# A change to a kernel

A Trainium2 kernel in Tile. Each change is traced through the code before it is run; then its result is given, and at the end why.

## The inputs

From the reference program:

~~~python
D_MODEL = 1024
BATCH = 1
SEQ = 1024
DEPTH = 1
MEM_LEN = 256
HG_HEADS = 8
HG_DK = 128
HG_DV = D_MODEL // HG_HEADS
HG_WIDTH = HG_HEADS * HG_DK
HG_VWIDTH = HG_HEADS * HG_DV
HG_CHUNK = 64
SWA_HEADS = 16
SWA_KV_HEADS = 2
SWA_HEAD_DIM = 64
SWA_GROUP = SWA_HEADS // SWA_KV_HEADS
SWA_WIDTH = SWA_HEADS * SWA_HEAD_DIM
SWA_KV_WIDTH = SWA_KV_HEADS * SWA_HEAD_DIM
SWA_WINDOW = 128
SWA_BLOCK = 128
MEM_HEADS = 4
MEM_HEAD_DIM = 256
MEM_WIDTH = MEM_HEADS * MEM_HEAD_DIM
N_BRANCHES = 3
NUM_BUCKETS = 32
MAX_DISTANCE = 128
D_FF = 4 * D_MODEL
LN_EPS = 1e-5
RMS_EPS = 1e-6
IN_SPLITS = (HG_WIDTH, HG_WIDTH, HG_VWIDTH, HG_VWIDTH, SWA_WIDTH, SWA_KV_WIDTH, SWA_KV_WIDTH, MEM_WIDTH, N_BRANCHES * D_MODEL)
IN_COLS = sum(IN_SPLITS)
kernel_name = "hybrid_hgrn2_swa_sink_memory_deepnorm"
_drawn_inputs = setup_inputs
def setup_inputs(seed: int = 0) -> dict:
    key = jax.random.key(seed)
    ks = jax.random.split(key, 18)
    beta = (8.0 * DEPTH) ** -0.25
    def nrm(k, shape, scale):
        return jax.random.normal(k, shape, jnp.float32) * scale
    return {
        "x": nrm(ks[0], (BATCH, SEQ, D_MODEL), 1.0),
        "mem": nrm(ks[1], (BATCH, MEM_LEN, D_MODEL), 1.0),
        "w_in": nrm(ks[2], (DEPTH, D_MODEL, IN_COLS), D_MODEL ** -0.5),
        "lb_logits": nrm(ks[3], (DEPTH + 1, HG_WIDTH), 0.1),
        "hg_norm_gain": 1.0 + nrm(ks[4], (DEPTH, HG_VWIDTH), 0.02),
        "swa_sinks": nrm(ks[5], (DEPTH, SWA_HEADS), 0.5),
        "rel_bias": nrm(ks[6], (NUM_BUCKETS, SWA_HEADS), 0.5),
        "w_mem_kv": nrm(ks[7], (DEPTH, D_MODEL, 2 * MEM_WIDTH), D_MODEL ** -0.5),
        "w_branch_hg": nrm(ks[8], (DEPTH, HG_VWIDTH, D_MODEL), HG_VWIDTH ** -0.5),
        "w_branch_swa": nrm(ks[9], (DEPTH, SWA_WIDTH, D_MODEL), SWA_WIDTH ** -0.5),
        "w_branch_mem": nrm(ks[10], (DEPTH, MEM_WIDTH, D_MODEL), MEM_WIDTH ** -0.5),
        "w_out": nrm(ks[11], (DEPTH, D_MODEL, D_MODEL), (D_MODEL ** -0.5) * beta),
        "ln1_g": 1.0 + nrm(ks[12], (DEPTH, D_MODEL), 0.02),
        "ln1_b": nrm(ks[13], (DEPTH, D_MODEL), 0.02),
        "w_up": nrm(ks[14], (DEPTH, D_MODEL, D_FF), D_MODEL ** -0.5),
        "w_down": nrm(ks[15], (DEPTH, D_FF, D_MODEL), (D_FF ** -0.5) * beta),
        "ln2_g": 1.0 + nrm(ks[16], (DEPTH, D_MODEL), 0.02),
        "ln2_b": nrm(ks[17], (DEPTH, D_MODEL), 0.02),
    }
def setup_inputs(seed=0):
    import zlib
    import numpy as np
    out = dict(_drawn_inputs(seed))
    spreads = {}
    factors = {'lb_logits': 3.799,
     'hg_norm_gain': 112.722,
     'swa_sinks': 200.0,
     'rel_bias': 22.088,
     'ln1_g': 2.775,
     'ln2_g': 23.324,
     'ln2_b': 23.481,
     'mem': 2.985,
     'w_mem_kv': 2.921,
     'w_branch_mem': 2.878,
     'ln1_b': 6.719,
     'w_branch_swa': 8.0}
    for name, (base, spread) in spreads.items():
        noise = np.random.default_rng([zlib.crc32(name.encode()), seed]).standard_normal(out[name].shape)
        drawn = base * np.exp(spread * noise) if base else spread * noise
        out[name] = __import__('jax').numpy.asarray(drawn.astype(out[name].dtype))
    for name, factor in factors.items():
        out[name] = (out[name] * factor).astype(out[name].dtype)
    return out
~~~

## The kernel

This version passes the check below. Parts that the changes do not touch are left out, as marked.

~~~python
import math
from contextlib import ExitStack
import concourse.bass as bass
import concourse.tile as tile
from concourse import mybir
from concourse._compat import with_exitstack
F32 = mybir.dt.float32
F32R = mybir.dt.float32r
I32 = mybir.dt.int32
AF = mybir.ActivationFunctionType
ALU = mybir.AluOpType
AX = mybir.AxisListType
P = 128
D = 1024
S = 1024
NK = D // P
TH = 512
NH = S // TH
NQ = TH // P
MEM = 256
NEG = -3.0e38
ALPHA = 2.0 ** 0.25
# ... lines 23 to 29 stand in the diff
    nc = tc.nc
    sb = ctx.enter_context(tc.tile_pool(name="sb", bufs=1))
    ps = ctx.enter_context(tc.tile_pool(name="ps", bufs=1, space=bass.MemoryType.PSUM))
    dr = ctx.enter_context(tc.tile_pool(name="dr", bufs=1, space=bass.MemoryType.DRAM))
    uid = [0]
    def nm(s):
        uid[0] += 1
        return f"{s}_{uid[0]}"
    BUFS = {"X": 2, "O": 2, "MG": 2, "BT": 2, "T": 4, "W": 4, "R": 4, "S": 2, "G": 4, "sm": 24}
    PB = {"z": 3, "s": 3, "t": 2}
    def st(tag, shape, dt=F32):
        return sb.tile(shape, dt, tag=tag, name=nm(tag), bufs=BUFS[tag])
    def const(name, shape, dt=F32):
        return sb.tile(shape, dt, tag="c_" + name, name=name, bufs=1)
    def pt(tag):
        return ps.tile([P, 512], F32, tag=tag, name=nm("p" + tag), bufs=PB[tag])
    def mm(o, l, r, start, stop, more=False):
        nc.tensor.matmul(o, lhsT=l, rhs=r, start=start, stop=stop, skip_group_check=more)
# ... lines 48 to 55 left out
    def split(hi, lo, src, lo_eng=None, hi_copy=None):
        (hi_copy or nc.scalar.copy)(hi, src)
        (lo_eng or nc.gpsimd).tensor_tensor(out=lo, in0=src, in1=f32(hi), op=ALU.subtract)
    def weight(src, lo_eng=None, hi_copy=None):
        raw = st("R", [P, 1024])
        nc.sync.dma_start(raw, src)
# ... lines 62 to 67 stand in the diff
        split(dst_hi, dst_lo, raw, lo_eng, hi_copy)
    def evict_split(hi, lo, src, scale=None):
        if scale is None:
            nc.scalar.copy(hi, src)
            nc.vector.tensor_tensor(out=lo, in0=src, in1=f32(hi), op=ALU.subtract)
        else:
            nc.scalar.activation(hi, src, AF.Copy, scale=scale)
            nc.vector.scalar_tensor_tensor(out=lo, in0=src, scalar=scale, in1=f32(hi), op0=ALU.mult,
                                           op1=ALU.subtract)
    def zt(src, xh, xl, o=None):
        w = weight(src)
        if o is None:
            o = pt("z")
        for k in range(NK):
            wh = w[:, 0, k * P:(k + 1) * P]
            wl = w[:, 1, k * P:(k + 1) * P]
            mm(o, wh, xh[:, k, :], k == 0, False)
            mm(o, wh, xl[:, k, :], False, False)
            mm(o, wl, xh[:, k, :], False, k == NK - 1)
        return o
    def zn(o, w, c, lh, ll):
        for n in range(4):
            ov = o[n // 2].rearrange("p (b c) -> p b c", b=2)[:, n % 2, :]
            ts = slice(n * P, (n + 1) * P)
            for k in range(4):
                rh, rl = w[:, 0, k * 256:(k + 1) * 256], w[:, 1, k * 256:(k + 1) * 256]
                mm(ov, lh[:, k, ts], rh, c == 0 and k == 0 and n % 2 == 0, False)
                mm(ov, lh[:, k, ts], rl, False, False)
                mm(ov, ll[:, k, ts], rh, False, c == 1 and n % 2 == 1 and k == 3)
    cst = const("cst", [P, 424])
    ident, causal, sinks = cst[:, 0:128], cst[:, 128:256], cst[:, 256:272]
# ... lines 99 to 105 stand in the diff
    nc.vector.memset(reset, 1.0)
    nc.vector.memset(reset.rearrange("p (c t) -> p c t", t=64)[:, :, 0:1], 0.0)
    at = const("at", [P, 4, P])
    nc.gpsimd.memset(at, 0.0)
    state = const("state", [P, 8, P])
    carry = const("carry", [P, 3, P], F32R)
    vv = const("vv", [P, 5, P])
    lb = const("lbv", [P, 8])
    c1 = const("c1", [P, 8])
    gainh = const("gainh", [P, 8])
    d_bias = dr.tile([16, 256], F32, name="d_bias")
    d_mkv = dr.tile([4, P, 1024], F32, name="d_mkv")
    d_h1 = dr.tile([8, P, 1024], F32, name="d_h1")
# ... lines 119 to 128 stand in the diff
    wraw = st("R", [P, 1024])
    mraw = st("MG", [P, 8, MEM])
    mraw = [mraw[:, 0:4], mraw[:, 4:8]]
    wfirst = st("W", [P, 2, 1024], F32R)
    for g in range(2):
        ws = slice(512 * g, 512 * g + 512)
        for u in range(2):
            us = slice(2 * u, 2 * u + 2)
            if u == 1:
                nc.sync.dma_start(wraw[:, ws], a["w_mk"][0][:, ws])
            nc.sync.dma_start(mraw[g][:, us], msrc[:, 4 * g + 2 * u:4 * g + 2 * u + 2, :])
# ... lines 140 to 146 stand in the diff
            w = wfirst if h == j == 0 else weight(a["w_mk"][2 * h + j], nc.vector)
            o = pt("z")
            for k in range(NK):
                wh = w[:, 0, k * P:(k + 1) * P]
                wl = w[:, 1, k * P:(k + 1) * P]
                xh, xl = mh[k // 4][:, k % 4, :], ml[k // 4][:, k % 4, :]
                mm(o[:, :MEM], wh, xh, k == 0, False)
                mm(o[:, :MEM], wh, xl, False, False)
                mm(o[:, :MEM], wl, xh, False, k == NK - 1)
            nc.scalar.copy(kv[:, j, :], o[:, :MEM])
        o = pt("s")
        ov = o.rearrange("p (b c) -> p b c", b=2)
        for c in range(2):
            w = weight(a["w_mv"][2 * h + c], nc.gpsimd if c and h else nc.vector)
            for b in range(2):
                for k in range(4):
# ... lines 163 to 166 left out
                    mm(ov[:, b, :], lh, rh, c == 0 and b == 0 and k == 0, False)
                    mm(ov[:, b, :], lh, rl, False, False)
                    mm(ov[:, b, :], ll, rh, False, c == 1 and b == 1 and k == 3)
        nc.vector.tensor_copy(kv[:, 2:4, :], ov)
        nc.sync.dma_start(d_mkv[h], kv.rearrange("p a b -> p (a b)"))
        if h == 0:
            nc.sync.dma_start(bcon, a["bcon"])
            nc.sync.dma_start(cst, a["cst"])
        if h == 2:
            pb = pt("t")
            mm(pb[:16, :256], bcon[:, 0:16], bcon[:, 16:272], True, True)
# ... lines 178 to 187 stand in the diff
    nc.vector.tensor_tensor(out=t2, in0=lbl[:, 1, :], in1=t0, op=ALU.subtract)
    nc.scalar.activation(t1, t1, AF.Exp)
    nc.scalar.activation(t2, t2, AF.Exp)
    nc.vector.tensor_tensor(out=t3, in0=t1, in1=t2, op=ALU.add)
    nc.vector.reciprocal(t3, t3)
    nc.vector.tensor_tensor(out=lb, in0=t1, in1=t3, op=ALU.mult)
# ... lines 194 to 199 stand in the diff
        pr = st("S", [P, 4, P])
        pm = strict.bitcast(I32).unsqueeze(1).broadcast_to([P, 2, P])
        def scores():
            mx, sm_, dn = small(4), small(4), small(4)
            ovs = [pt("s").rearrange("p (t s) -> p t s", t=2) for _ in range(2)]
            if first:
                for i in range(2):
                    nc.vector.memset(ovs[i][:, :, 0:P], NEG)
            for t in range(2):
                qs, ks = slice(n * P, (n + 1) * P), slice(n * P + s0, n * P + 256)
                for i in range(2):
                    mm(ovs[i][:, t, s0:], q[:, t, i, qs], kk[:, i, ks], True, False)
# ... lines 212 to 214 left out
            for i in range(2):
                nc.vector.copy_predicated(ovs[i][:, :, P:], pm, ovs[i][:, :, 0:P])
                for t in range(2):
                    j = 2 * t + i
                    jj = 4 * tp + j
                    nc.vector.tensor_tensor_reduce(
                        out=pr[:, j, :], in0=ovs[i][:, t, P:], in1=bt[:, jj, ::-1],
                        scale=1.0, scalar=sinks[:, jj:jj + 1], op0=ALU.add, op1=ALU.max,
                        accum_out=mx[:, j:j + 1])
            nc.vector.tensor_tensor(out=dn, in0=sinks[:, 4 * tp:4 * tp + 4], in1=mx, op=ALU.subtract)
            nc.vector.tensor_scalar(out=mx, in0=mx, scalar1=-1.0, scalar2=None, op0=ALU.mult)
            for j in range(4):
                nc.scalar.activation(pr[:, j, :], pr[:, j, :], AF.Exp, bias=mx[:, j:j + 1],
                                     accum_out=sm_[:, j:j + 1])
# ... lines 229 to 237 stand in the diff
                for t in range(2):
                    c = (i * 2 + t) * P
                    nc.tensor.transpose(o[:, c:c + P], pr[:, 2 * t + i, :], ident)
            nc.vector.tensor_tensor(out=px[:, 1, :].rearrange("p (j q) -> p j q", q=P),
                                    in0=o.rearrange("p (j q) -> p j q", q=P),
                                    in1=causal.unsqueeze(1).broadcast_to([P, 4, P]), op=ALU.mult)
# ... lines 244 to 253 stand in the diff
        bt = st("BT", [P, 16, P])
        nc.sync.dma_start(bt, bass.AP(tensor=d_bias[:].tensor, offset=d_bias[:].offset,
                                      ap=[[1, P], [256, 16], [1, P]]))
        kk = st("T", [P, 3, 640], F32R)
        if hf:
            nc.gpsimd.tensor_copy(kk[:, :, 0:128], f32(carry))
            nc.gpsimd.tensor_copy(vv[:, 0, :], vv[:, 4, :])
        o = zt(a["w_skv"][0], *x)
        for i in range(2):
            r, r2 = slice(64 * i, 64 * i + 64), slice(64 - 64 * i, 128 - 64 * i)
            nc.scalar.copy(kk[r, i, 128:640], o[r])
            nc.vector.tensor_copy(kk[r2, i, 128:640], o[r])
            nc.vector.tensor_tensor(out=kk[r, 2, 128:640], in0=o[r], in1=f32(kk[r, i, 128:640]), op=ALU.subtract)
# ... lines 267 to 271 left out
        def z_sq(q, tp, t):
            o = zt(a["w_sq"][2 * tp + t], *x)
            for i in range(2):
                r, r2 = slice(64 * i, 64 * i + 64), slice(64 - 64 * i, 128 - 64 * i)
                nc.scalar.activation(q[r, t, i, :], o[r], AF.Copy, scale=0.125)
                nc.vector.scalar_tensor_tensor(out=q[r2, t, i, :], in0=o[r], scalar=0.125, in1=f32(q[r, t, i, :]),
                                               op0=ALU.mult, op1=ALU.subtract)
        def z_gate(m):
            o = zt(a["w_gate"][8 + m], *x)
            nc.scalar.activation(merged[m // 4][:, m % 4, :], o, AF.Tanh, scale=0.5)
        q = st("T", [P, 2, 2, TH], F32R)
        z_sq(q, 0, 0)
        tv = pt("t")
        for n in range(NQ):
            nc.tensor.transpose(tv[:, n * P:(n + 1) * P], vt[:, n * P:(n + 1) * P], ident)
        nc.scalar.copy(vv[:, 1:5, :], tv.rearrange("p (n c) -> p n c", c=P))
        z_sq(q, 0, 1)
        while deferred:
            deferred.pop(0)()
# ... lines 291 to 330 stand in the diff
        t = mg if th is None else th
        nc.vector.scalar_tensor_tensor(out=t, in0=t, scalar=1.0, in1=o, op0=ALU.add, op1=ALU.mult)
        if th is not None:
            nc.gpsimd.tensor_tensor(out=mg, in0=mg, in1=th, op=ALU.add)
        return mg
    def mem_q(h, x):
        q = st("T", [P, 2, 2, TH], F32R)
        def z(t):
            o = zt(a["w_mq"][2 * h + t], *x)
            evict_split(q[:, t, 0, :], q[:, t, 1, :], o, 0.0625)
        return q, z
    def mem_head(h, q, oh, ol):
        wkv = weight(d_mkv[h])
# ... lines 344 to 346 left out
        def scores():
            for qp in range(2):
                pr = prs[qp]
# ... lines 350 to 352 left out
                for i in range(2):
                    n = 2 * qp + i
                    cs = slice(n * P, (n + 1) * P)
# ... lines 356 to 366 left out
        def rest():
            px = [st("BT", [P, 2, TH], F32R) for _ in range(2)]
            for qp in range(2):
                o = pt("t")
                ov = o.rearrange("p (b q) -> p b q", b=2)
                for b in range(2):
                    for i in range(2):
                        nc.tensor.transpose(ov[:, b, i * P:(i + 1) * P], prs[qp][:, i, b * P:(b + 1) * P], ident)
                cs = slice(2 * qp * P, (2 * qp + 2) * P)
                evict_split(px[0][:, :, cs], px[1][:, :, cs], ov)
            for t in range(2):
                o = pt("s")
                steps = [(b, vl, pl) for b in range(2) for vl, pl in ((0, 0), (0, 1), (1, 0))]
                for e, (b, vl, pl) in enumerate(steps):
# ... lines 381 to 397 stand in the diff
            for hh in range(4):
                nc.vector.tensor_tensor_scan(out=gg[:, hh, :], data0=reset, data1=gg[:, hh, :], initial=0.0,
                                             op0=ALU.mult, op1=ALU.add)
            nc.scalar.activation(el, gg.rearrange("p h (c t) -> p h c t", t=64)[:, :, :, 63], AF.Exp)
# ... lines 402 to 408 stand in the diff
        wk = st("BT", [P, 4, TH])
        qm, kt, sp, os_ = (wk[:, e, :] for e in range(4))
        sp = sp.rearrange("p (n d) -> p n d", d=P)
        osv = os_.rearrange("p (n d) -> p n d", d=P)
        km = fk[:, hh, :]
        box = {}
        def z_q():
            zq = zt(a["w_hq"][h], *x)
            nc.scalar.activation(qm, gg[:, hh, :], AF.Exp)
# ... lines 418 to 429 stand in the diff
                nc.tensor.transpose(ko[:, n * P:(n + 1) * P], km[:, n * P:(n + 1) * P], ident)
            nc.scalar.copy(kt, ko)
            ao = pt("s")
            for n in range(4):
                cs = slice(n * P, (n + 1) * P)
                mm(ao[:, cs], km[:, cs], qm[:, cs], True, True)
            nc.vector.copy_predicated(at, causal.bitcast(I32).unsqueeze(1).broadcast_to([P, 4, P]),
                                      ao.rearrange("p (n c) -> p n c", n=4))
            ko = pt("s")
            for n in range(4):
                mm(ko[:, n * P:(n + 1) * P], kt[:, n * P:(n + 1) * P], v[:, n, vs], True, True)
            am4 = small(4)
            nc.vector.tensor_tensor(out=am4[:, 0:3], in0=el[:, hh, 1:7:2], in1=el[:, hh, 2:8:2], op=ALU.mult)
            if hf:
                nc.vector.tensor_scalar(out=sp[:, 0, :], in0=state[:, h, :], scalar1=el[:, hh, 0:1],
                                        scalar2=None, op0=ALU.mult)
            for n in range(3 if hf else 4):
                dst = sp[:, n + 1, :] if n < 3 else state[:, h, :]
                sc = am4[:, n:n + 1] if n < 3 else el[:, hh, 7:8]
                if n == 0 and not hf:
                    nc.vector.tensor_scalar(out=dst, in0=ko[:, 0:P], scalar1=sc, scalar2=None, op0=ALU.mult)
                else:
                    nc.vector.tensor_tensor(out=dst, in0=ko[:, n * P:(n + 1) * P], in1=sp[:, n, :], op=ALU.add)
                    nc.vector.tensor_scalar(out=dst, in0=dst, scalar1=sc, scalar2=None, op0=ALU.mult)
        def outp():
            oo = pt("s")
            for n in range(4):
                mm(oo[:, n * P:(n + 1) * P], at[:, n, :], v[:, n, vs], n == 0, False)
# ... lines 458 to 463 stand in the diff
            rr = rsqrt(nc, small, ss, 1.0 / P, RMS_EPS, mhalf, 4)
            nc.vector.tensor_tensor(out=osv, in0=oo.rearrange("p (n d) -> p n d", d=P),
                                    in1=rr.unsqueeze(2).broadcast_to([P, 4, P]), op=ALU.mult)
        def last():
            to = pt("t")
            for n in range(4):
                nc.tensor.transpose(to[:, n * P:(n + 1) * P], os_[:, n * P:(n + 1) * P], ident)
            sg = box["sg"]
# ... lines 472 to 478 stand in the diff
        q0 = []
        def first_q(t):
            if not q0:
                q0.extend(mem_q(0, x))
            q0[1](t)
        ob_ = swa_phase(hf, x, merged, [lambda: first_q(0), lambda: first_q(1)])
        for m in range(8):
            proj("w_b1", m, ob_, merged)
# ... lines 487 to 493 stand in the diff
            if h < 3:
                q, zq = mem_q(h + 1, x)
# ... lines 496 to 542 stand in the diff
                mhi.append(st("BT", [P, 4, TH], F32R))
                mlo.append(st("T", [P, 4, TH], F32R))
            split(mhi[m // 4][:, m % 4, :], mlo[m // 4][:, m % 4, :], mg)
            if m == 5:
                nx = (st("X", [P, NK, TH], F32R), st("X", [P, NK, TH], F32R))
                nsrc = d_h1t if hf else xsrc[:, :, TH:2 * TH]
            if m >= 6:
                load_x(nsrc, m - 6, nx, nc.vector)
        x = nx
        if hf == 0:
            r = st("O", [P, 4, D])
# ... lines 554 to 561 left out
        for f in range(2):
            oo = [pt("ssst"[n] if f == 0 else "zzzt"[n]) for n in range(4)]
            cols = slice(f * 512, (f + 1) * 512)
# ... lines 565 to 581 left out
        def flip_h1(n, rb, hf=hf):
# ... lines 583 to 593 left out
            left = st("R", [P, 8, P])
            nc.sync.dma_start(left, d_h1t[:, :, ts])
            right = st("R", [P, 8, P])
            for g in range(2):
# ... lines 598 to 601 left out
                nc.scalar.copy(right[:, 4 * g:4 * g + 4, :], o.rearrange("p (k t) -> p k t", k=4))
            b11, b21, b12, b22 = left[:, 0:4], left[:, 4:8], right[:, 0:4], right[:, 4:8]
            def part(j, src, eng):
                hi, lo = xs[j]
                split(hi[:, :, ts], lo[:, :, ts], src, eng)
            part(3, b22, nc.vector)
            nc.vector.tensor_tensor(out=b11, in0=b12, in1=b11, op=ALU.subtract)
            part(5, b11, nc.gpsimd)
            nc.vector.tensor_tensor(out=b12, in0=b22, in1=b12, op=ALU.subtract)
            part(7, b12, nc.vector)
            nc.vector.tensor_tensor(out=b22, in0=b22, in1=b11, op=ALU.subtract)
            part(6, b22, nc.gpsimd)
# ... lines 614 to 625 stand in the diff
            nc.sync.dma_start(d_h1[4 * hf + n], rb)
# ... lines 627 to 663 stand in the diff
        nc.sync.dma_start(d_p1[i], s1)
        d = pt("s")
        prod(d, w1, 1, 2)
        c11 = st("G", [P, TH])
        add(c11, d, s1)
# ... lines 669 to 690 stand in the diff
        add(r1[:, H], r1[:, H], r0[:, L], ALU.subtract)
        w4 = st("W", [P, 2, 1024], F32R)
        split(w4[:, 0, L], w4[:, 1, L], r1[:, H], nc.vector)
        add(r0[:, H], r0[:, H], r1[:, H], ALU.subtract)
        w3 = halves(r0, nc.gpsimd)
        o = pt("z")
        if i >= EARLY:
            prod(o, w1, 0, 1)
            s1 = snap(o)
        if late[0]:
            late[0]()
        if i >= EARLY:
# ... lines 703 to 708 left out
        s2 = snap(o) if i >= EARLY else plus(o, p1)
# ... lines 710 to 712 left out
        s3 = snap(o) if i >= EARLY else plus(o, p1)
# ... lines 714 to 716 left out
        b_ = pt("t")
# ... lines 718 to 721 left out
        def rest(i=i, f=f, w3=w3, b_=b_, s2=s2):
            prod(b_, w3, 1, 3, False)
            add(f[:, 2, :], b_, s2)
            act2(f[:, 2, :])
            g = [st("S", [P, 2, TH]) for _ in range(2)]
            add(g[0][:, 0, :], f[:, 0, :], f[:, 2, :], ALU.subtract)
            nc.sync.dma_start(d_ff[i, 7], g[0][:, 0, :])
            if i >= NFF - 2:
                nc.sync.dma_start(d_ff[i, 0], f[:, 2, :])
            add(f[:, 2, :], f[:, 2, :], f[:, 3, :])
            nc.sync.dma_start(d_ff[i, 5], f[:, 2, :])
            add(g[0][:, 1, :], f[:, 3, :], g[0][:, 0, :], ALU.subtract)
            nc.sync.dma_start(d_ff[i, 6], g[0][:, 1, :])
            add(g[1][:, 0, :], f[:, 1, :], g[0][:, 1, :], ALU.subtract)
            nc.sync.dma_start(d_ff[i, 3], g[1][:, 0, :])
        late[0] = rest
# ... lines 738 to 747 left out
    def wd_raw(c):
        src = a["w_down"][4 * c:4 * c + 4].rearrange("(j m) p d -> m p j d", m=2)
# ... lines 750 to 757 left out
    def operands(c, j, wsrc):
        raw = st("R", [P, 2, TH])
# ... lines 760 to 793 left out
    for c in range(NC - 1):
        m0, m1 = wd_raw(c)
        b11, b12, b21, b22 = m0[:, :, 0], m0[:, :, 1], m1[:, :, 0], m1[:, :, 1]
# ... lines 797 to 828 left out
    for j in range(2):
        for m in range(2):
            i = NFF - 2 + j
            raw = st("R", [P, 2, TH])
# ... lines 833 to 840 left out
    for b in (4, 5, 6, 7, 0, 1, 2, 3):
# ... lines 842 to 844 left out
        for ch in range(2):
            cs = slice(ch * TH, (ch + 1) * TH)
# ... lines 847 to 856 left out
        layer_norm(nc, small, parts, bn[:, 0:2, :], lng, lnb, LN_EPS, mhalf,
                   lambda cs, v, b=b: nc.sync.dma_start(outv[b][:, cs], v), b != 3)
# ... lines 859 to 881 left out
        for v, cs in parts:
# ... lines 883 to 890 left out
    for v, cs in parts:
# ... lines 892 to 898 left out
def layout(inputs):
# ... lines 900 to 908 left out
    hq, hfw, hi, hg, sq, sk, sv, mq, gl = (win[:, cuts[i]:cuts[i + 1]] for i in range(9))
# ... lines 910 to 967 left out
~~~

## The check

Each version is built for the chip and then run in the instruction-level simulator with its race detector on. The run must end, and the outputs must be finite and agree with the reference within bounds. A version can fail by a data race, a semaphore race, a deadlock, NaN or inf, wrong values, a read of memory that it has not written, or a refusal by the build. The simulator fills memory that was never written with NaN and refuses most reads of bytes that still belong to an earlier tile. Tile gives a tile its slot at its first write; tiles of one tag take their slots in the order in which the code first writes them, while other ready work may be reordered; a deadlock over slots is found when the kernel is built. The race detector takes semaphore waits and drains, with what follows from them, as order. Queue order serves between TensorE's matmuls and transposes, except in the row-tile case below; on another engine it does not order a compute instruction's write after an earlier compute instruction's read, whatever the distance. It also counts as data races, when nothing orders them, two engines on one PSUM bank and 32-partition quadrant, reads included; two matmuls from different row tiles of one tiling mode into one bank and quadrant; and two Pool instructions in which different Q7 cores both read or both write the same 16 partitions, the cores being counted from each operand's start partition. A wait on an engine's compute instruction covers its earlier compute instructions. Most reads of SBUF or PSUM bytes last written under another tensor's name are refused, padding included.

## Change 1, to the kernel above

~~~diff
--- before.py
+++ after.py
@@ -23,7 +23,8 @@
 LN_EPS = 1e-5
 RMS_EPS = 1e-6
 NFF = 4096 // 256
-EARLY = 8
+EARLY = 10
+EARLY_Z = 12
 HEAD_ORDER = [8 * i + 2 * tp + t for tp in range(4) for t in range(2) for i in range(2)]
 @with_exitstack
 def hybrid_layer(ctx: ExitStack, tc: tile.TileContext, a: dict, out: bass.AP):
@@ -62,6 +63,10 @@
         w = st("W", [P, 2, 1024], F32R)
         split(w[:, 0, :], w[:, 1, :], raw, lo_eng or lo_engine(), hi_copy)
         return w
+    def load_here(hi, lo, src, lo_eng=None):
+        raw = st("R", [P, 1024]).rearrange("p (k t) -> p k t", t=src.shape[-1])
+        nc.sync.dma_start(raw, src)
+        split(hi, lo, raw, lo_eng)
     def load_split(dst_hi, dst_lo, src, n, lo_eng=None, hi_copy=None):
         raw = st("R", [P, 1024]).rearrange("p (k t) -> p k t", t=n)
         nc.sync.dma_start(raw, src)
@@ -99,7 +104,7 @@
     lbl = cst[:, 272:288].rearrange("p (r h) -> p r h", r=2)
     gain = cst[:, 288:296]
     strict = cst[:, 296:424]
-    bcon = st("MG", [P, 2048])[:32, :272]
+    bcon = st("G", [P, TH])[:32, :272]
     mhalf = const("mhalf", [P, 8])
     nc.vector.memset(mhalf, -0.5)
     reset = const("reset", [P, 512])
@@ -119,10 +124,12 @@
     d_ff = dr.tile([NFF, 8, P, TH], F32, name="d_ff")
     d_p1 = dr.tile([EARLY, P, TH], F32, name="d_p1")
     d_h1t = dr.tile([P, NK, TH], F32, name="d_h1t")
+    d_z = dr.tile([16, 4, P, TH], F32, name="d_z")
+    d_g1 = dr.tile([EARLY_Z, P, TH], F32, name="d_g1")
     xsrc = a["xT"].rearrange("(k p) t -> p k t", p=P)
     msrc = a["memT"].rearrange("(k p) t -> p k t", p=P)
-    mh = [st("T", [P, 4, MEM], F32R) for _ in range(2)]
-    ml = [st("T", [P, 4, MEM], F32R) for _ in range(2)]
+    mh, ml = (st("T", [P, 2, 4, MEM], F32R) for _ in range(2))
+    mh, ml = [mh[:, 0], mh[:, 1]], [ml[:, 0], ml[:, 1]]
     def load_x(src, g, dst, lo_eng):
         load_split(dst[0][:, 2 * g:2 * g + 2, :], dst[1][:, 2 * g:2 * g + 2, :], src[:, 2 * g:2 * g + 2, :], TH,
                    lo_eng)
@@ -140,7 +147,43 @@
             split(mh[g][:, us], ml[g][:, us], mraw[g][:, us], nc.vector)
             if u == 1:
                 split(wfirst[:, 0, ws], wfirst[:, 1, ws], wraw[:, ws], nc.vector, nc.vector.tensor_copy)
-    x = (st("X", [P, NK, TH], F32R), st("X", [P, NK, TH], F32R))
+    xs = {}
+    def operand_tiles():
+        for j, tag in ((3, "O"), (5, "O")):
+            t = st(tag, [P, 2, 4, TH], F32R)
+            xs[j] = (t[:, 0], t[:, 1])
+        for j, tag in ((6, "MG"), (7, "BT"), (4, "T")):
+            xs[j] = tuple(st(tag, [P, 4, TH], F32R) for _ in range(2))
+    def operand_left():
+        t = (st("X", [P, NK, TH], F32R), st("X", [P, NK, TH], F32R))
+        xs[1] = (t[0][:, 0:4], t[1][:, 0:4])
+        xs[2] = (t[0][:, 4:8], t[1][:, 4:8])
+        return t
+    def combine(left, right, part, eng):
+        b11, b21, b12, b22 = left[0], left[1], right[0], right[1]
+        part(3, b22, 0)
+        eng.tensor_tensor(out=b11, in0=b12, in1=b11, op=ALU.subtract)
+        part(5, b11, 1)
+        eng.tensor_tensor(out=b12, in0=b22, in1=b12, op=ALU.subtract)
+        part(7, b12, 0)
+        eng.tensor_tensor(out=b22, in0=b22, in1=b11, op=ALU.subtract)
+        part(6, b22, 1)
+        eng.tensor_tensor(out=b21, in0=b21, in1=b22, op=ALU.subtract)
+        part(4, b21, 0)
+    x = operand_left()
+    operand_tiles()
+    def x_left(k):
+        v = slice(k, k + 5, 4)
+        load_here(x[0][:, v, :], x[1][:, v, :], xsrc[:, v, 0:TH], nc.vector)
+    def x_rest(k):
+        t = []
+        for hv in (slice(0, TH), slice(TH, S)):
+            raw = st("R", [P, 2, TH])
+            nc.sync.dma_start(raw, xsrc[:, k:k + 5:4, hv])
+            t.append((raw[:, 0], raw[:, 1]))
+        def part(j, src, e):
+            split(xs[j][0][:, k], xs[j][1][:, k], src, nc.gpsimd if e else nc.vector)
+        combine(t[0], t[1], part, nc.vector)
     for h in range(4):
         kv = st("S", [P, 4, MEM])
         for j in range(2):
@@ -178,10 +221,7 @@
             ext = st("G", [P, 512])
             nc.vector.tensor_copy(ext[:16, :256], pb[:16, :256])
             nc.scalar.dma_start(d_bias, ext[:16, :256])
-        if h < 3:
-            load_x(xsrc[:, :, 0:TH], h, x, nc.vector)
-            if h == 2:
-                load_x(xsrc[:, :, 0:TH], 3, x, nc.vector)
+        x_left(h)
     t0, t1, t2, t3 = small(8), small(8), small(8), small(8)
     nc.vector.tensor_tensor(out=t0, in0=lbl[:, 0, :], in1=lbl[:, 1, :], op=ALU.max)
     nc.vector.tensor_tensor(out=t1, in0=lbl[:, 0, :], in1=t0, op=ALU.subtract)
@@ -194,6 +234,152 @@
     nc.vector.tensor_scalar(out=c1, in0=lb, scalar1=-0.5, scalar2=0.5, op0=ALU.mult, op1=ALU.add)
     nc.vector.tensor_scalar(out=gainh, in0=gain, scalar1=0.5, scalar2=None, op0=ALU.mult)
     deferred = []
+    L, H = slice(0, TH), slice(TH, 2 * TH)
+    def prod(o, w, g, j, start=True):
+        hi, lo = xs[j]
+        for k in range(4):
+            c = g * TH + k * P
+            wh, wl = w[:, 0, c:c + P], w[:, 1, c:c + P]
+            mm(o, wh, hi[:, k, :], start and k == 0, False, not start)
+            mm(o, wh, lo[:, k, :], False, False, not start)
+            mm(o, wl, hi[:, k, :], False, k == 3, not start)
+    def snap(o, t=None):
+        if t is None:
+            t = st("G", [P, TH])
+        nc.scalar.copy(t, o)
+        return t
+    def add(o, a_, b_, op=ALU.add):
+        nc.vector.tensor_tensor(out=o, in0=a_, in1=b_, op=op)
+    def plus(o, v):
+        t = st("G", [P, TH])
+        add(t, o, v)
+        return t
+    def load_raw(src):
+        t = st("R", [P, 1024])
+        nc.sync.dma_start(t, src)
+        return t
+    def halves(t, eng):
+        w = st("W", [P, 2, 1024], F32R)
+        split(w[:, 0, :], w[:, 1, :], t, eng)
+        return w
+    def copy_out(o):
+        t = st("G", [P, TH])
+        nc.vector.tensor_copy(t, o)
+        return t
+    late = [None]
+    def finish_late():
+        if late[0]:
+            late[0]()
+            late[0] = None
+    def two(src, keep, emit):
+        w1 = halves(load_raw(src), nc.gpsimd)
+        o = pt("z")
+        prod(o, w1, 0, 1)
+        finish_late()
+        s1 = keep(o)
+        d = pt("s")
+        prod(d, w1, 1, 2)
+        emit(0, d, s1)
+        return o
+    def prepare(src0, src1, first):
+        r0 = load_raw(src0)
+        w1 = halves(r0, nc.gpsimd) if first else None
+        r1 = load_raw(src1)
+        def sub(o, a_, b_, op=ALU.subtract):
+            nc.gpsimd.tensor_tensor(out=o, in0=a_, in1=b_, op=op)
+        sub(r0[:, L], r0[:, L], r1[:, L])
+        sub(r1[:, L], r1[:, L], r1[:, H], ALU.add)
+        w2 = halves(r1, nc.gpsimd)
+        sub(r1[:, H], r1[:, H], r0[:, L])
+        w4 = st("W", [P, 2, 1024], F32R)
+        split(w4[:, 0, L], w4[:, 1, L], r1[:, H], nc.vector)
+        sub(r0[:, H], r0[:, H], r1[:, H])
+        return w1, w2, w4, halves(r0, nc.gpsimd)
+    def run(ws, p1, held, emit):
+        w1, w2, w4, w3 = ws
+        o = held or pt("z")
+        if w1 is not None:
+            prod(o, w1, 0, 1)
+            s1 = copy_out(o)
+        finish_late()
+        if w1 is not None:
+            d = pt("s")
+            prod(d, w1, 1, 2)
+            emit(0, d, s1)
+        prod(o, w4, 0, 6, p1 is not None)
+        s2 = copy_out(o) if p1 is None else plus(o, p1)
+        c = pt("s")
+        prod(c, w2, 1, 4)
+        prod(o, w3, 0, 7, False)
+        s3 = copy_out(o) if p1 is None else plus(o, p1)
+        emit(1, c, s3)
+        b_ = pt("t")
+        prod(b_, w2, 0, 5)
+        emit(3, b_, s3)
+        def rest():
+            prod(b_, w3, 1, 3, False)
+            emit(2, b_, s2)
+        late[0] = rest
+    zrows = [("w_gate", 0), ("w_gate", 16), ("w_hf", 0), ("w_hg", 0)]
+    def zsrc(i):
+        name, base = zrows[i // 4]
+        m = base + 2 * (i % 4)
+        return a[name][m], a[name][m + 1]
+    def forget(f, h):
+        nc.vector.tensor_scalar(out=f, in0=f, scalar1=1.0, scalar2=c1[:, h:h + 1], op0=ALU.add, op1=ALU.mult)
+        nc.vector.tensor_scalar(out=f, in0=f, scalar1=lb[:, h:h + 1], scalar2=None, op0=ALU.add)
+    def z_emit(i):
+        box = []
+        def emit(b, o, s_):
+            if not box:
+                box.append(st("T", [P, 4, TH]))
+            f = box[0][:, b, :]
+            add(f, o, s_)
+            if i < 12:
+                nc.scalar.activation(f, f, AF.Tanh, scale=0.5)
+            else:
+                th = st("G", [P, TH])
+                nc.scalar.activation(th, f, AF.Tanh, scale=0.5)
+                nc.vector.scalar_tensor_tensor(out=f, in0=th, scalar=1.0, in1=f, op0=ALU.add, op1=ALU.mult)
+            if 8 <= i < 12:
+                forget(f, 2 * (i - 8) + b % 2)
+            nc.sync.dma_start(d_z[i, b], f)
+        return emit
+    def z_keep(i):
+        def keep(o):
+            t = copy_out(o)
+            nc.sync.dma_start(d_g1[i], t)
+            return t
+        return keep
+    def z_p1(i):
+        def load():
+            t = st("G", [P, TH])
+            nc.sync.dma_start(t, d_g1[i])
+            return t
+        return load
+    def z_first(i):
+        def emit(b, o, s_):
+            t = st("G", [P, TH])
+            add(t, o, s_)
+            nc.scalar.activation(t, t, AF.Tanh, scale=0.5)
+            if i >= 8:
+                forget(t, 2 * (i - 8) + b % 2)
+            nc.sync.dma_start(d_z[i, b], t)
+        return emit
+    for i in range(EARLY_Z):
+        two(zsrc(i)[0], z_keep(i), z_first(i))
+        if i in (2, 4, 6, 8):
+            x_rest(i // 2 - 1)
+    for i in range(16):
+        ws = prepare(*zsrc(i), i >= EARLY_Z)
+        run(ws, z_p1(i)() if i < EARLY_Z else None, None, z_emit(i))
+    finish_late()
+    def zload(t, grp, m, hf):
+        nc.sync.dma_start(t, d_z[4 * grp + m // 2, 2 * hf + m % 2])
+    def zgate(grp, m, hf):
+        t = st("G", [P, TH])
+        zload(t, grp, m, hf)
+        return t
     def swa_unit(hf, tp, n, q, kk, bt, px, ob):
         first = hf == 0 and n == 0
         s0 = 128 if first else 0
@@ -229,9 +415,7 @@
             nc.scalar.activation(dn, dn, AF.Exp)
             nc.vector.tensor_tensor(out=dn, in0=dn, in1=sm_, op=ALU.add)
             nc.vector.reciprocal(dn, dn)
-            for j in range(4):
-                nc.vector.tensor_scalar(out=pr[:, j, :], in0=pr[:, j, :], scalar1=dn[:, j:j + 1],
-                                        scalar2=None, op0=ALU.mult)
+            nc.vector.tensor_tensor(out=pr, in0=pr, in1=dn.unsqueeze(2).broadcast_to([P, 4, P]), op=ALU.mult)
         def flip():
             o = pt("t")
             for i in range(2):
@@ -244,10 +428,13 @@
             if not first:
                 nc.vector.tensor_tensor(out=px[:, 0, :], in0=o, in1=px[:, 1, :], op=ALU.subtract)
         def pv():
+            if not ob:
+                ob.append(pt("s"))
+            oq = ob[0].rearrange("p (n x) -> p n x", n=2)
             for s_ in ([1] if first else [0, 1]):
                 for i in range(2):
                     cs = slice(64 * i, 64 * i + 64)
-                    mm(ob[cs, n % 2, :], vv[:, n + s_, cs], px[:, s_, i * 256:(i + 1) * 256], s_ == 0 or first,
+                    mm(oq[cs, n % 2, :], vv[:, n + s_, cs], px[:, s_, i * 256:(i + 1) * 256], s_ == 0 or first,
                        s_ == 1)
         return scores, flip, pv
     def swa_phase(hf, x, merged, fill_last):
@@ -291,40 +478,40 @@
         oh = st("O", [P, NK, TH], F32R)
         ol = st("O", [P, NK, TH], F32R)
         pxa = st("T", [P, 2, 2, TH])
-        pend = None
+        units = []
+        def finish_unit(u):
+            tp, n, fl, pv, ob = units[u]
+            pv()
+            if n % 2:
+                cols = slice((n - 1) * P, (n + 1) * P)
+                src = ob[0].rearrange("p (n t q) -> p t n q", n=2, t=2)
+                for t in range(2):
+                    evict_split(oh[:, 2 * tp + t, cols].rearrange("p (n q) -> p n q", n=2),
+                                ol[:, 2 * tp + t, cols].rearrange("p (n q) -> p n q", n=2), src[:, t])
         for tp in range(4):
             if tp < 3:
                 qn = st("T", [P, 2, 2, TH], F32R)
                 fill = [lambda: z_sq(qn, tp + 1, 0), lambda: z_gate(2 * tp), lambda: z_sq(qn, tp + 1, 1),
                         lambda: z_gate(2 * tp + 1)]
             else:
-                fill = [lambda: z_gate(6), lambda: z_gate(7)] + fill_last
+                fill = fill_last + [lambda: z_gate(6), lambda: z_gate(7)]
             for n in range(4):
-                if n % 2 == 0:
-                    ob = pt("s")
-                sc, fl, pv = swa_unit(hf, tp, n, q, kk, bt, pxa[:, n % 2], ob.rearrange("p (n x) -> p n x", n=2))
+                u = 4 * tp + n
+                box = units[u - 1][4] if n % 2 else []
+                sc, fl, pv = swa_unit(hf, tp, n, q, kk, bt, pxa[:, n % 2], box)
+                units.append((tp, n, fl, pv, box))
                 sc()
-                if pend:
-                    pend()
                 fill[n]()
-                fl()
-                def pend(pv=pv, n=n, tp=tp, ob=ob):
-                    pv()
-                    if n % 2:
-                        cols = slice((n - 1) * P, (n + 1) * P)
-                        src = ob.rearrange("p (n t q) -> p t n q", n=2, t=2)
-                        for t in range(2):
-                            evict_split(oh[:, 2 * tp + t, cols].rearrange("p (n q) -> p n q", n=2),
-                                        ol[:, 2 * tp + t, cols].rearrange("p (n q) -> p n q", n=2), src[:, t])
+                if u:
+                    units[u - 1][2]()
+                if u > 1:
+                    finish_unit(u - 2)
             if tp < 3:
                 q = qn
-        pend()
+        finish_unit(14)
+        units[15][2]()
+        finish_unit(15)
         return oh, ol
-    def gate(br, m, x):
-        o = zt(a["w_gate"][8 * br + m], *x)
-        th = st("G", [P, TH])
-        nc.scalar.activation(th, o, AF.Tanh, scale=0.5)
-        return th
     def proj(wname, m, oo, merged, th=None):
         mg = merged[m // 4][:, m % 4, :]
         o = zt(a[wname][m], *oo)
@@ -381,17 +568,12 @@
                     mm(o, mv[vl][:, b, t * P:(t + 1) * P], px[pl][:, b, :], e == 0, e == len(steps) - 1)
                 evict_split(oh[:, 2 * h + t, :], ol[:, 2 * h + t, :], o)
         return scores, rest
-    def hg_gates(b4, x):
+    def hg_gates(b4, hf):
         fk = st("T", [P, 4, TH])
         gg = st("T", [P, 4, TH])
         el = sb.tile([P, 4, 8], F32, tag="el", name=nm("el"), bufs=2)
-        def one(hh):
-            h = 4 * b4 + hh
-            o = zt(a["w_hf"][h], *x)
-            f = fk[:, hh, :]
-            nc.scalar.activation(f, o, AF.Tanh, scale=0.5)
-            nc.vector.tensor_scalar(out=f, in0=f, scalar1=1.0, scalar2=c1[:, h:h + 1], op0=ALU.add, op1=ALU.mult)
-            nc.vector.tensor_scalar(out=f, in0=f, scalar1=lb[:, h:h + 1], scalar2=None, op0=ALU.add)
+        for hh in range(4):
+            zload(fk[:, hh, :], 2, 4 * b4 + hh, hf)
         def finish():
             nc.scalar.activation(gg, fk, AF.Ln)
             nc.vector.tensor_scalar(out=fk, in0=fk, scalar1=-1.0, scalar2=1.0, op0=ALU.mult, op1=ALU.add)
@@ -402,7 +584,7 @@
             gp = gg.rearrange("p h (c u t) -> p (h c) u t", u=2, t=64)
             nc.vector.tensor_tensor(out=gp[:, :, 0, :], in0=gp[:, :, 0, :],
                                     in1=gp[:, :, 0, 63:64].broadcast_to([P, 16, 64]), op=ALU.subtract)
-        return fk, gg, el, one, finish
+        return fk, gg, el, finish
     def hg_head(hf, h, fk, gg, el, x, v, oh, ol):
         hh = h % 4
         vs = slice((h % 2) * P, (h % 2 + 1) * P)
@@ -418,12 +600,6 @@
             nc.vector.tensor_tensor(out=qm, in0=zq, in1=qm, op=ALU.mult)
             nc.scalar.activation(gg[:, hh, :], gg[:, hh, :], AF.Exp, scale=-1.0)
             nc.vector.tensor_tensor(out=km, in0=km, in1=gg[:, hh, :], op=ALU.mult)
-        def z_g():
-            zg = zt(a["w_hg"][h], *x)
-            sg = st("G", [P, TH])
-            nc.scalar.activation(sg, zg, AF.Tanh, scale=0.5)
-            nc.vector.scalar_tensor_tensor(out=sg, in0=sg, scalar=1.0, in1=zg, op0=ALU.add, op1=ALU.mult)
-            box["sg"] = sg
         def mid():
             ko = pt("t")
             for n in range(4):
@@ -458,6 +634,7 @@
             for n in range(0 if hf else 1, 4):
                 cs = slice(n * P, (n + 1) * P)
                 mm(oo[:, cs], qm[:, cs], sp[:, n, :], False, n == 3)
+            box["sg"] = zgate(3, h, hf)
             ss = small(4)
             for n in range(4):
                 nc.scalar.activation(osv[:, n, :], oo[:, n * P:(n + 1) * P], AF.Square, accum_out=ss[:, n:n + 1])
@@ -472,7 +649,7 @@
             nc.vector.scalar_tensor_tensor(out=sg, in0=to, scalar=gainh[:, h:h + 1], in1=sg, op0=ALU.mult,
                                            op1=ALU.mult)
             split(oh[:, h, :], ol[:, h, :], sg, nc.vector)
-        return z_q, z_g, mid, outp, last
+        return z_q, mid, outp, last
     outv = out.rearrange("(b p) d -> b p d", p=P)
     for hf in range(NH):
         merged = [st("MG", [P, 4, TH]) for _ in range(2)]
@@ -487,7 +664,17 @@
         oh = st("O", [P, NK, TH], F32R)
         ol = st("O", [P, NK, TH], F32R)
         q = q0[0]
-        ths = []
+        def zv(g):
+            vo = [pt("z"), pt("z")]
+            for c in range(2):
+                w = weight(a["w_hi"][2 * g + c])
+                zn(vo, w, c, x[0][:, 4 * c:4 * c + 4, :], x[1][:, 4 * c:4 * c + 4, :])
+            def keep():
+                v = st("S", [P, 4, 256])
+                for n2 in range(2):
+                    nc.scalar.copy(v[:, 2 * n2:2 * n2 + 2, :], vo[n2].rearrange("p (b c) -> p b c", b=2))
+                return v
+            return keep
         for h in range(4):
             sc, rest = mem_head(h, q, oh, ol)
             sc()
@@ -496,47 +683,40 @@
                 zq(0)
                 zq(1)
             else:
-                ths = [gate(2, 0, x), gate(2, 1, x)]
+                keep = zv(0)
             rest()
+        v = keep()
+        fk, gg, el, finish = hg_gates(0, hf)
+        finish()
         for m in range(8):
-            if m < 6:
-                ths.append(gate(2, m + 2, x))
-            proj("w_b2", m, (oh, ol), merged, ths[m])
+            proj("w_b2", m, (oh, ol), merged, zgate(1, m, hf))
         oh = st("O", [P, NK, TH], F32R)
         ol = st("O", [P, NK, TH], F32R)
-        prev = None
+        heads = []
+        nxt = {0: v}
         for h in range(8):
-            if h % 4 == 0:
-                fk, gg, el, one, finish = hg_gates(h // 4, x)
-                for hh in range(4):
-                    one(hh)
+            if h == 0:
+                heads.append(hg_head(hf, 0, fk, gg, el, x, v, oh, ol))
+                heads[0][0]()
+            if h == 2:
+                fk, gg, el, finish = hg_gates(1, hf)
                 finish()
-            if h % 2 == 0:
-                v = st("S", [P, 4, 256])
-                vo = [pt("z"), pt("z")]
-                for c in range(2):
-                    w = weight(a["w_hi"][h + c])
-                    zn(vo, w, c, x[0][:, 4 * c:4 * c + 4, :], x[1][:, 4 * c:4 * c + 4, :])
-                for n2 in range(2):
-                    nc.scalar.copy(v[:, 2 * n2:2 * n2 + 2, :], vo[n2].rearrange("p (b c) -> p b c", b=2))
-            z_q, z_g, mid, outp, last = hg_head(hf, h, fk, gg, el, x, v, oh, ol)
-            z_q()
-            if prev:
-                prev[0]()
-            z_g()
-            mid()
-            if prev:
-                prev[1]()
-            prev = (outp, last)
-        ths = [gate(0, 0, x)]
-        prev[0]()
-        ths.append(gate(0, 1, x))
-        prev[1]()
+            if h:
+                heads[h - 1][2]()
+            heads[h][1]()
+            if h % 2 == 0 and h < 6:
+                v = zv(h // 2 + 1)()
+                nxt[h // 2 + 1] = v
+            if h:
+                heads[h - 1][3]()
+            if h < 7:
+                heads.append(hg_head(hf, h + 1, fk, gg, el, x, nxt[(h + 1) // 2], oh, ol))
+                heads[h + 1][0]()
+        heads[7][2]()
+        heads[7][3]()
         mhi = mlo = None
         for m in range(8):
-            if m < 6:
-                ths.append(gate(0, m + 2, x))
-            mg = proj("w_b0", m, (oh, ol), merged, ths[m])
+            mg = proj("w_b0", m, (oh, ol), merged, zgate(0, m, hf))
             if m % 4 == 0:
                 if m == 0:
                     mhi, mlo = [], []
@@ -614,12 +794,9 @@
             nc.vector.tensor_tensor(out=b21, in0=b21, in1=b22, op=ALU.subtract)
             part(4, b21, nc.vector)
         if hf == 1:
-            xs = {1: (nx[0][:, 0:4], nx[1][:, 0:4]), 2: (nx[0][:, 4:8], nx[1][:, 4:8])}
-            for j, tag in ((3, "O"), (5, "O")):
-                t = st(tag, [P, 2, 4, TH], F32R)
-                xs[j] = (t[:, 0], t[:, 1])
-            for j, tag in ((6, "MG"), (7, "BT"), (4, "T")):
-                xs[j] = tuple(st(tag, [P, 4, TH], F32R) for _ in range(2))
+            xs[1] = (nx[0][:, 0:4], nx[1][:, 0:4])
+            xs[2] = (nx[0][:, 4:8], nx[1][:, 4:8])
+            operand_tiles()
         for n in range(4):
             rb = r[n // 2][:, n % 2, :]
             layer_norm(nc, small, rb, bn[n][:, 0:2, :], lng, lnb, 4.0 * LN_EPS, mhalf, None, hf == 0 or n < 2)
@@ -627,37 +804,11 @@
             deferred.append(lambda n=n, rb=rb: flip_h1(n, rb))
     def psum(k):
         return pt("zstzszst"[k % 8])
-    def prod(o, w, g, j, start=True):
-        hi, lo = xs[j]
-        for k in range(4):
-            c = g * TH + k * P
-            wh, wl = w[:, 0, c:c + P], w[:, 1, c:c + P]
-            mm(o, wh, hi[:, k, :], start and k == 0, False, not start)
-            mm(o, wh, lo[:, k, :], False, False, not start)
-            mm(o, wl, hi[:, k, :], False, k == 3, not start)
-    def snap(o):
-        t = st("G", [P, TH])
-        nc.scalar.copy(t, o)
-        return t
-    def add(o, a_, b_, op=ALU.add):
-        nc.vector.tensor_tensor(out=o, in0=a_, in1=b_, op=op)
-    def plus(o, v):
-        t = st("G", [P, TH])
-        add(t, o, v)
-        return t
     def act2(t):
         nc.scalar.activation(t, t, AF.Relu)
         nc.scalar.activation(t, t, AF.Square)
-    def load_raw(m):
-        t = st("R", [P, 1024])
-        nc.sync.dma_start(t, a["w_up"][m])
-        return t
-    def halves(t, eng):
-        w = st("W", [P, 2, 1024], F32R)
-        split(w[:, 0, :], w[:, 1, :], t, eng)
-        return w
     def first_two(i):
-        w1 = halves(load_raw(2 * i), nc.gpsimd)
+        w1 = halves(load_raw(a["w_up"][2 * i]), nc.gpsimd)
         o = pt("z")
         prod(o, w1, 0, 1)
         s1 = snap(o)
@@ -669,22 +820,20 @@
         act2(c11)
         nc.sync.dma_start(d_ff[i, 1], c11)
     for i in range(EARLY):
-        if i in (3, 4):
+        first_two(i)
+        if i % 2 and i < 8:
             deferred.pop(0)()
-            deferred.pop(0)()
-        first_two(i)
     late = [None]
-    L, H = slice(0, TH), slice(TH, 2 * TH)
     for i in range(NFF):
         f = st("T", [P, 4, TH])
-        r0 = load_raw(2 * i)
+        r0 = load_raw(a["w_up"][2 * i])
         if i < EARLY:
             p1 = st("G", [P, TH])
             nc.sync.dma_start(p1, d_p1[i])
             nc.sync.dma_start(f[:, 0, :], d_ff[i, 1])
         else:
             w1 = halves(r0, nc.gpsimd)
-        r1 = load_raw(2 * i + 1)
+        r1 = load_raw(a["w_up"][2 * i + 1])
         add(r0[:, L], r0[:, L], r1[:, L], ALU.subtract)
         add(r1[:, L], r1[:, L], r1[:, H])
         w2 = halves(r1, nc.gpsimd)
~~~

### Trace

1. Hunks, in diff order.
- `EARLY` goes from 8 to 10, and `EARLY_Z = 12` is new.
- `load_here` is new and takes one R tile per call.
- `bcon` moves from tag MG to tag G.
- DRAM tiles `d_z` and `d_g1` are new. `mh`/`ml` become two T tiles instead of four.
- `operand_tiles`, `operand_left`, `combine`, `x_left` and `x_rest` are new (tags X, O, MG, BT, T, R).
- `x_left(h)` replaces `load_x` in the memory loop.
- A seven-product stage `two`/`prepare`/`run` fills `d_z` (tags R, W, G, T; banks z, s, t).
- swa: a broadcast `tensor_tensor` replaces four scalings; `ob` is allocated inside `pv`; `flip` runs one unit late and `pv` two units late.
- `gate` and `z_g` go. `hg_gates` loads from `d_z`.
- `zv` is new, and the head loop becomes a pipeline over `heads`.
- FFN helpers move up, and deferred flips run after i = 1, 3, 5, 7.

2. Slot sizes. `mh` is 2·4·256·4 = 8192 B, the size of `[P, 4, TH]`. `xs[3]` and `xs[5]` are 16384 B each, as `[P, NK, TH]` is in O. `bcon` takes 272 of 512 columns. No tag grows.

3. T slots early on: `mh`, `ml`, the two `xs[4]` tiles, then the `z_emit` box. `mh` and `ml` end with the memory loop, which leaves two slots for boxes. Box i-1 ends in `finish_late()`, which precedes any emit of i. MG: the two `xs[6]` tiles need the `mraw` slot, and `mraw` ends after its splits. Closed.

4. Who writes `xs` before `prod`? `x_left(0..3)` writes k and k+4 of `x`, so `xs[1]` and `xs[2]` are complete. `two` reads only those. `x_rest(0..3)` runs after i = 2, 4, 6, 8 and fills j = 3, 5, 7, 6, 4 for k = 0..3. `slice(3, 8, 4)` gives 3 and 7. All of this precedes the first `run`. Closed.

5. Algebra. With A = [r0; r1], `prepare` gives w2 = [A21+A22 | A22], w4 = A21+A22-A11, w3 = [A11-A21 | A12-w4]. `combine` gives T1 in 5, T3 in 7, T2 in 6 and B21-T2 in 4. Then o = P1+P6, then +P7. `emit(1, c, s3)` is C21, `emit(3, b_, s3)` is C22, and `emit(2, b_, s2)` is C12 after P3 is added. `zload` reads `2 * hf + m % 2`: C21 is row 1, half 0, so index 1; C12 is index 2. For i < 12, `prod(o, w4, 0, 6, True)` restarts the bank and `plus` adds the stored P1. Correct.

6. `b_` is read and then accumulated further with start False. The Trainium skill's PSUM page allows a synchronised mid-group read, and VectorE reads do not change the has_written bits. Each product has its own bank, so no other start clears it.

7. W slots in `run`: w1, w2, w4, w3 of i plus w3 of i-1 make five against four for i >= 12. Can w3(i) get a slot? w1(i) is released by `prod(o, w1, 0, 1)` and `prod(d, w1, 1, 2)`, w3(i-1) by `rest`, and none of these reads w3(i). No cycle. G: s2(i-1), s1(i) and one `th` fit four slots; later s2, s3 and one `th` do.

8. Gates. Group 2 is stored after `forget` with h = 2(i-8) + b%2, which equals m. Group 3 holds (tanh+1)·z, as `z_g` made it. Groups 0 and 1 use bases 0 and 16. Correct.

9. swa pipeline. At u = 5: `sc(5)`, fill, `flip(4)`, `finish_unit(3)`. `pxa[:, n % 2]`: `flip(5)` comes at u = 6, after `finish_unit(3)` at u = 5. `pr` has two S slots: pr(6) needs pr(4), which `flip(4)` released. Banks s: two for scores plus one `ob` make three. `ob` of units 4 and 5 is first written at u = 6 and evicted at u = 7, before the next `ob` at u = 8. At tp = 3, T holds kk, q, pxa and the memory q: four. The tail runs `finish_unit(14)`, `flip(15)`, `finish_unit(15)`. Closed.

10. `zv(0)` holds two of three z banks through `rest()`, which uses t and s. `w_hi[2 * g + c]` matches the old `h + c`. `v`: v2 takes v0's slot at h = 2, after outp(1) has read v0. Closed.

11. Head loop by hand: which `fk`, `gg`, `el` does each head receive?
- Before the loop: `hg_gates(0, hf)`, heads 0..3 in rows 0..3.
- h = 0: head 0 is made, and head 1 at the end, with group 0.
- h = 1: head 2 at the end, with group 0.
- h = 2: `fk, gg, el, finish = hg_gates(1, hf)` rebinds the names first. At the end of the same trip, `heads.append(hg_head(hf, h + 1, fk, gg, el, ...))` makes head 3, with group 1.
- h = 3: head 4, group 1, row 0. h = 6: head 7, group 1, row 3.

Head 3 has `hh = h % 4` = 3, so it takes row 3 of group 1, which belongs to head 7. Row 3 of group 0 is never used.

12. What does that do to head 7? Head 3's `z_q` works in place: `nc.scalar.activation(gg[:, hh, :], gg[:, hh, :], AF.Exp, scale=-1.0)`, and `km` (`fk` row 3) is multiplied by it. Head 7 then runs `activation(qm, gg[:, hh, :], AF.Exp)` on exp(-g) rather than g.

13. Size of g. `lb` is the softmax of two logits of spread about 0.38, so about 0.5. f = lb + (1-lb)·sigmoid(z) with z near unit normal is about 0.75, and its log about -0.3. The scan resets every 64 tokens, and second halves of 128-token chunks stay unshifted, so g falls to about -18. exp(-g) is then near 6e7. fp32 exp overflows above about 88, reached once g < -4.5, about fifteen tokens in. `qm` is inf in much of head 7.

14. Propagation. `tensor_tensor(out=qm, in0=zq, in1=qm)` keeps inf. The second `Exp` with scale -1 gives 0, so `km` is 0 there. `mm(ao[:, cs], km[:, cs], qm[:, cs], True, True)` forms 0·inf = NaN, the causal copy takes it into `at`, and `outp` mixes it into `oo`. `w_b0` spreads it to every feature.

15. The rest. Four deferred flips are popped by i = 7, before the NFF loop reads j = 3..7. `late` is rebound after `finish_late()` emptied it. `d_p1` has EARLY = 10 rows. At h = 2, T holds fk and gg twice: four slots. `r` for hf = 1 is in left-out lines; its flips still precede their readers.

16. Weighing. No build refusal, slot cycle or race was found. The certain fault is the rebinding at h = 2, one trip before head 3 is made. Wrong gates for head 3 alone would give finite wrong values, but the shared in-place row makes head 7 overflow, so non-finite values should be reported. Wrong values is the fallback, should the overflow stay bounded.

Verdict before the run: it produces NaN or inf (chance of passing: 2 in 100).

### Result

The version produced NaN or inf.

~~~text
NonfiniteError: dt.float32@T_753_5742_set+1536:[[2048, 128], [1, 512]]_acted has 24606 nonfinite elements, 37.5457763671875%
~~~

## Trying a fix

Steps 11 to 13 found this fault. In the message, `+1536` is row 3 of a `[P, 4, TH]` T tile, likely group 1's `gg` read by head 7's `Exp`. 37.5% equals 48 of 128 tokens, step 13's overflow. Repair: rebind after head 3 is made, before head 4.

~~~diff
--- before.py
+++ after.py
@@ -699,5 +699,5 @@
                 heads.append(hg_head(hf, 0, fk, gg, el, x, v, oh, ol))
                 heads[0][0]()
-            if h == 2:
+            if h == 3:
                 fk, gg, el, finish = hg_gates(1, hf)
                 finish()
~~~

Head 3 is made at the end of h = 2 with group 0, and head 4 at the end of h = 3 with group 1, so every in-place row serves one head. T still holds two pairs in four slots, `el` two in two, and the first pair ends with head 3. The remaining risk includes a race or wrong values in code after the old stop, as in the `w_b0` projections, the second half and the FFN. The traced order there looks sound. Chance of passing: 85 in 100.

The patched version passed the check.

The run confirms that moving the rebinding one trip later lets the whole program end with values within bounds; it was not run on a chip. The patch cures the fault. Group 1's loads and `finish()` now stand one trip later in the code, at the start of the trip that makes head 4 at its end.

## Why change 1 failed

The deciding rule comes from the code: a Python name passes whatever it is bound to at the call, so a head keeps the group that `fk`, `gg` and `el` name when `hg_head` is called. The version before the change rebound them only at `if h % 4 == 0`, before building that same trip's head. By the code a chip would also be harmed: head 3 gets wrong gates and head 7 a doubly exponentiated row (not run).

The trace in hindsight. Steps 11 to 13 decided it and named the real cause. Step 16 is false in "one trip before head 3 is made": the rebinding and head 3 both fall in trip h = 2, as step 11 says. Step 14's path through 0·inf to `w_b0` is not shown by the run, since the message names a T tile, likely at the first overflow. The result settles step 16's doubt whether the overflow stays bounded: it does not. The patched version bears out, in the simulator, the closings of steps 3 to 10 on slots, algebra and the swa pipeline. Step 15 left the `r` tile of hf = 1 to left-out lines. Step 6 is false in "Each product has its own bank": `o` takes P1, P6 and P7, and `b_` takes P5 and P3, as step 5 says; what holds is that no start falls on `b_` between its two products. No second fault showed.

To carry over. When a loop is pipelined so that head h + 1 is built during trip h, check that every name rebound per group (`fk`, `gg`, `el`) is still the one that head h + 1 needs, above all at the group boundary and where a row is rewritten in place.
